# A change to a kernel

A Trainium2 kernel in raw Bass. Each change is traced through the code before it is run; then its result is given, and at the end why.

## The inputs

From the reference program:

~~~python
D_MODEL = 1024
BATCH = 1
SEQ = 256
DEPTH = 2
DEC_BATCH = 1
DEC_SEQ = 1024
PAST_LEN = 256
GRID_W = 64
N_HEADS = 16
HEAD_DIM = D_MODEL // N_HEADS
WIN_H = 8
WIN_W = 16
Q_BW = WIN_W
KEY_BW = 2 * WIN_W
CTX_QBLOCK = 128
D_FF = ((8 * D_MODEL // 3 + 255) // 256) * 256
N_BANDS = 16
PE_DIM = 1 + 2 * N_BANDS
FILT_W = 64
MOD_SHIFT = 0.05
DECAY_MIN = math.log(1e2) / 1.5
DECAY_MAX = math.log(1e2) / 0.3
N_HY = (DEPTH + 1) // 2
N_NA = DEPTH // 2
ALPHA = (2 * DEPTH) ** 0.25
BETA = (8 * DEPTH) ** -0.25
LN_EPS = 1e-5
kernel_name = "hyena_natten_deepnorm_dit_step"
_drawn_inputs = setup_inputs
def setup_inputs(seed: int = 0) -> dict:
    key = jax.random.key(seed)
    ks = iter(jax.random.split(key, 40))
    f32 = jnp.float32
    def nrm(shape, scale):
        return jax.random.normal(next(ks), shape, f32) * scale
    D = D_MODEL
    return {
        "x_prompt": nrm((BATCH, SEQ, D), 1.0),
        "x_sample": nrm((DEC_BATCH, DEC_SEQ, D), 1.0),
        "cache_k": nrm((DEC_BATCH, N_NA, N_HEADS, PAST_LEN, HEAD_DIM), 1.0),
        "cache_v": nrm((DEC_BATCH, N_NA, N_HEADS, PAST_LEN, HEAD_DIM), 1.0),
        "c": nrm((DEC_BATCH, D), 1.0),
        "c_ctx": nrm((D,), 1.0),
        "ada_w": nrm((DEPTH, D, 6 * D), 0.5 * D ** -0.5),
        "ada_b": nrm((DEPTH, 6 * D), 0.02),
        "ln1_g": 1.0 + nrm((DEPTH, D), 0.02),
        "ln1_b": nrm((DEPTH, D), 0.02),
        "ln2_g": 1.0 + nrm((DEPTH, D), 0.02),
        "ln2_b": nrm((DEPTH, D), 0.02),
        "ffn_w_in": nrm((DEPTH, D, 2 * D_FF), D ** -0.5),
        "ffn_w_out": nrm((DEPTH, D_FF, D), BETA * D_FF ** -0.5),
        "hy_w_in": nrm((N_HY, D, 3 * D), D ** -0.5),
        "hy_sconv_w": nrm((N_HY, 3, 3 * D), 3 ** -0.5),
        "hy_sconv_b": nrm((N_HY, 3 * D), 0.02),
        "hy_pe_w1": nrm((N_HY, PE_DIM, FILT_W), PE_DIM ** -0.5),
        "hy_pe_b1": nrm((N_HY, FILT_W), 0.02),
        "hy_pe_w2": nrm((N_HY, FILT_W, FILT_W), FILT_W ** -0.5),
        "hy_pe_b2": nrm((N_HY, FILT_W), 0.02),
        "hy_pe_w3": nrm((N_HY, FILT_W, 2 * D), FILT_W ** -0.5),
        "hy_sin_freq": 1.0 + nrm((N_HY, 2, FILT_W), 0.1),
        "hy_decay": jax.random.uniform(next(ks), (N_HY, 2 * D), f32, DECAY_MIN, DECAY_MAX),
        "hy_bias": nrm((N_HY, D), 1.0),
        "hy_w_out": nrm((N_HY, D, D), BETA * D ** -0.5),
        "na_w_qkv": nrm((N_NA, D, 3 * D), D ** -0.5),
        "na_rpb": nrm((N_NA, N_HEADS, 2 * WIN_H - 1, 2 * WIN_W - 1), 0.1),
        "na_w_out": nrm((N_NA, D, D), BETA * D ** -0.5),
    }
def setup_inputs(seed=0):
    import zlib
    import numpy as np
    out = dict(_drawn_inputs(seed))
    spreads = {}
    factors = {'cache_k': 8.0, 'cache_v': 7.547, 'na_rpb': 64.0}
    for name, (base, spread) in spreads.items():
        noise = np.random.default_rng([zlib.crc32(name.encode()), seed]).standard_normal(out[name].shape)
        drawn = base * np.exp(spread * noise) if base else spread * noise
        out[name] = __import__('jax').numpy.asarray(drawn.astype(out[name].dtype))
    for name, factor in factors.items():
        out[name] = (out[name] * factor).astype(out[name].dtype)
    return out
~~~

## The kernel

This version passes the check below. Parts that the changes do not touch are left out, as marked.

~~~python
import concourse.bass as bass
from concourse import mybir
from collections import namedtuple
from contextlib import ExitStack
import math
import numpy as np
F32 = mybir.dt.float32
F32R = mybir.dt.float32r
BF16 = mybir.dt.bfloat16
ALU = mybir.AluOpType
ACT = mybir.ActivationFunctionType
AX = mybir.AxisListType
# ... lines 13 to 20 left out
NH, HD = 16, 64
# ... lines 22 to 35 left out
def hyena_natten_step(nc, t):
    ctx = ExitStack()
    with ctx:
        names = [0]
        def sb(name, shape, dt=F32, where=ctx):
            names[0] += 1
            return where.enter_context(nc.sbuf_tensor(f"{name}_{names[0]}", shape, dt))
        def sem(name, where=ctx):
            names[0] += 1
            if where is ctx:
                return ctx.enter_context(nc.semaphore(f"{name}_{names[0]}"))
            handle = nc.alloc_semaphore(f"{name}_{names[0]}")
            stage_sems.append(handle)
            return handle
# ... lines 50 to 88 left out
        w_loaded = [sem("w_loaded0"), sem("w_loaded1")]
        w_hi, w_split, w_used = sem("w_hi"), sem("w_split"), sem("w_used")
        def at(c, i=None, n=0):
            return c if i is None or n == 0 else i * n + c
        def load_entry(sp, c, src, i=None, n=0, width=1024):
# ... lines 94 to 96 left out
        def split_hi(act, c, i=None, n=0, width=1024):
# ... lines 98 to 101 left out
            act.activation(wh[:, s, 0:width], raw[:, s, 0:width], ACT.Copy).then_inc(w_hi, 1)
# ... lines 103 to 119 left out
        def modulation(dve, done, layer, sc, sh, ln):
            m0 = layer * 48
            scale, shift = mod[:, m0 + sc * 8:m0 + sc * 8 + 8, :], mod[:, m0 + sh * 8:m0 + sh * 8 + 8, :]
            dve.tensor_scalar(aff[:, 0, :, :], scale, 1.0, None, ALU.add).then_inc(done, 1)
# ... lines 124 to 126 left out
            else:
                g = ln_p[:, ln, :].unsqueeze(2).to_broadcast([128, 8, 2])
                b = ln_p[:, ln + 1, :].unsqueeze(2).to_broadcast([128, 8, 2])
                dve.tensor_tensor(aff[:, 1, :, :], aff[:, 0, :, :], b, ALU.mult).then_inc(done, 1)
                dve.wait_ge(done, 2)
                dve.tensor_tensor(aff[:, 1, :, :], aff[:, 1, :, :], shift, ALU.add).then_inc(done, 1)
                dve.tensor_tensor(aff[:, 0, :, :], aff[:, 0, :, :], g, ALU.mult).then_inc(done, 1)
                dve.tensor_scalar(axs[:, :, :], ln_p[:, ln:ln + 2, :], ALPHA, None, ALU.mult).then_inc(done, 1)
# ... lines 135 to 137 left out
        with stage() as st:
# ... lines 139 to 160 left out
            negt = place("negt", REST + 16384, [128, 10])
            cvec = place("cvec", REST + 16448, [128, 8, 2])
            w1 = place("pe_w1", REST + 16512, [PE_DIM, FILT])
            w2 = place("pe_w2", REST + 16768, [FILT, FILT])
            fcol = place("fcol", REST + 17024, [FILT, 4])
            za = place("za", REST, [128, TOK])
            zb = place("zb", REST + 5120, [128, TOK])
            cb = place("silu_c", REST + 10240, [128, 2, 1024])
# ... lines 169 to 175 stand in the diff
            m_in, c_in, hdb_ok, mlp_mm, arg_ok, dve_s, hd_ok = [
                sem(n, st) for n in ("m_in", "c_in", "hdb_ok", "mlp_mm", "arg_ok", "dve_s", "hd_ok")]
            f_w = [sem(f"f_w{b}", st) for b in range(2)]
            g_out = [sem(f"g_out{b}", st) for b in range(4)]
            ag_in = [sem(f"ag_in{b}", st) for b in range(8)]
            x_in = [sem(f"x_in{k}", st) for k in range(KT)]
            dec_ok, pe_k, win_ok, ker_ok, pq_ok, ph_ok, pl_ok, dft, odd_ok, spec_ev, pe_c, mod_ok = [
                sem(n, st) for n in ("dec_ok", "pe_k", "win_ok", "ker_ok", "pq_ok", "ph_ok", "pl_ok", "dft", "odd_ok", "spec_ev",
                                 "pe_c", "mod_ok")]
            coef, xh_ok, xm_ok, xl_p, xl_v = [sem(n, st) for n in ("coef", "xh_ok", "xm_ok", "xl_p", "xl_v")]
# ... lines 186 to 194 stand in the diff
            def gbank(g):
                return pg[1][:, g % 2 * 512:g % 2 * 512 + 512]
            def basis_part(j, hl):
                return bas[j // 5][:, j % 5, hl, :]
            def made_in(s):
                q, j = s // 10, s % 10
                if q == 3 or j > 7:
                    return ()
# ... lines 203 to 211 left out
            def _(sp):
# ... lines 213 to 249 left out
                    sp.wait_ge(spec_ev, 1 + s + 1)
                    a = j // 2
                    for side, tile in enumerate((a, 4 + (a ^ 1)) if j < 8 else (8, 9)):
                        sp.dma_start(spec[tile, :, j % 2, 256 * q:256 * q + 256], gout[:, s % 4, side, :]).then_inc(g_out[s % 4], 16)
                    if s == 20:
                        load_entry(sp, ei, wsrc(ei))
                        load_entry(sp, ei + 1, wsrc(ei + 1))
                for b in range(4):
                    sp.wait_ge(g_out[b], 320)
# ... lines 259 to 265 stand in the diff
                load_ada(0)
                load_ada(1)
                for i in range(4):
                    for cc in range(2):
                        for role in range(3):
# ... lines 271 to 277 stand in the diff
                                sp.wait_ge(s_ok, i * 2 + (cc + 1))
# ... lines 279 to 286 stand in the diff
            def _(pool):
                pool.memset(meanw[:, :], 1.0 / D)
                pool.memset(eps[:, :], EPS)
                def basis_lo(j):
                    w = basis_width(j)
                    pool.wait_ge(w_hi, j + 1)
                    pool.tensor_tensor(basis_part(j, 1)[:, 0:w], raw[:, j % 2, 0:w], basis_part(j, 0)[:, 0:w].bitcast(F32),
                                       ALU.subtract).then_inc(w_split, 1)
                def pq_low(g):
# ... lines 296 to 307 left out
                        if g % 10:
                            pq_low(g - 1)
                        if g % 10 == 9:
                            pq_low(g)
                def x_low(k):
                    pool.wait_ge(xm_ok, k + 1)
                    pool.tensor_tensor(xk(k, 1), xr[k // 4][:, k % 4, 1, :], xk(k, 0).bitcast(F32),
                                       ALU.subtract).then_inc(xl_p, 1)
                split_lo(pool, ei)
# ... lines 317 to 325 stand in the diff
                    w = basis_width(j)
                    act.wait_ge(w_loaded[j % 2], 16 * (j // 2) + 16)
                    if j == 1:
                        act.wait_ge(pe_c, 16)
                    act.activation(basis_part(j, 0)[:, 0:w], raw[:, j % 2, 0:w], ACT.Copy).then_inc(w_hi, 1)
                def decay(q):
                    act.wait_ge(f_w[q % 2], 32 * (q // 2) + 32)
                    act.activation(dec[:, q % 2, :, :], dec[:, q % 2, :, :], ACT.Abs).then_inc(dec_ok, 1)
                    act.wait_ge(dec_ok, q + 1)
                def window(g):
                    if g >= 2:
                        act.wait_ge(pq_ok, g - 1)
                    act.activation(win[:, g % 2, :, :], dec[:, g // 10 % 2, :, :], ACT.Exp,
                                   scale=negt[:, g % 10:g % 10 + 1]).then_inc(win_ok, 1)
                def pq_high(g):
# ... lines 341 to 345 left out
                    act.activation(pq_h[g // 10 % 2][:, g % 10, :, :], pq[:, g % 2, :, :], ACT.Copy).then_inc(ph_ok, 1)
                def odd_half(s):
# ... lines 348 to 350 left out
                    act.activation(odd[:, s % 2, :], bank(s)[:, 256:512], ACT.Copy).then_inc(odd_ok, 1)
                def x_high(k):
# ... lines 353 to 357 left out
                    for p, (p0, p1) in enumerate(PARTS):
                        ins = act.activation(xk(k, 0)[:, p0:p1], xr[k // 4][:, k % 4, 1, p0:p1], ACT.Identity,
                                             scale=aff[:, 0, k, p:p + 1], bias=aff[:, 1, k, p:p + 1])
# ... lines 361 to 369 left out
                act.activation(hdb[:, 0, :], hd2[:, 0:128], ACT.Copy).then_inc(hd_ok, 1)
                act.activation(hdb[:, 1, :], hd2[:, LS:LS + 128], ACT.Copy).then_inc(hd_ok, 1)
# ... lines 372 to 392 left out
                        split_hi(act, ei + j)
                    odd_half(s)
                    if q == 3:
                        for k in X_AFTER.get(j, ()):
                            x_high(k)
                def high(i, cc, r):
                    b0, b1, src = TR[r]
                    act.wait_ge(tr, 1 + i * 6 + (3 * cc + r + 1))
# ... lines 401 to 406 stand in the diff
                    for cc in range(2):
# ... lines 408 to 415 stand in the diff
                                dst = za
                            elif role == 1:
                                act.wait_ge(x0_out, 1 + i * 32 + 16 * cc)
                                dst = zb
                            else:
                                act.wait_ge(s_out, i * 32 + (16 * cc + 16))
                                act.wait_ge(fold, i * 2 + (cc + 1))
                                dst = zb
# ... lines 424 to 430 stand in the diff
                dve.wait_ge(m_in, 64)
                for layer, (b, q) in enumerate(((0, 2), (1, 3))):
                    dve.wait_ge(mlp_mm, layer + 1)
                    dve.tensor_scalar(arg[:, :], ps_mlp[0:FILT, 0:TOK], fcol[:, b:b + 1],
                                      fcol[:, q:q + 1], ALU.add, ALU.mult).then_inc(dve_s, 1)
                    dve.wait_ge(dve_s, 5 * layer + 1)
                    dve.tensor_scalar(cyc[:, :], arg[:, :], 1.0 / (2 * math.pi), MAGIC, ALU.mult,
                                      ALU.add).then_inc(dve_s, 1)
# ... lines 439 to 441 left out
                    dve.scalar_tensor_tensor(arg[:, :], cyc[:, :], -TWO_PI_HI, arg[:, :], ALU.mult,
                                             ALU.add).then_inc(dve_s, 1)
                    dve.wait_ge(dve_s, 5 * layer + 4)
                    dve.scalar_tensor_tensor(arg[:, :], cyc[:, :], -TWO_PI_LO, arg[:, :], ALU.mult,
                                             ALU.add).then_inc(dve_s, 1)
# ... lines 447 to 452 left out
                dve.sem_inc(conv, 1)
                dve.sem_inc(tl_ok, 1)
                def generate(g):
# ... lines 456 to 458 left out
                    dve.scalar_tensor_tensor(ker, ker, 0.05, gbank(g), ALU.add, ALU.mult).then_inc(ker_ok, 1)
# ... lines 460 to 462 left out
                    dve.tensor_tensor(pq[:, g % 2, 0, :], win[:, g % 2, 0, :], win[:, g % 2, 1, :], ALU.add)
                    dve.tensor_tensor(pq[:, g % 2, 1, :], win[:, g % 2, 0, :], win[:, g % 2, 1, :],
                                      ALU.subtract).then_inc(pq_ok, 1)
                def combine(s):
# ... lines 467 to 471 left out
                    dve.tensor_tensor(gout[:, s % 4, 0, :], even, odd[:, s % 2, :], ALU.add)
                    if j % 2 == 0:
                        ins = dve.tensor_tensor(gout[:, s % 4, 1, :], even, odd[:, s % 2, :], ALU.subtract)
                    else:
                        ins = dve.scalar_tensor_tensor(gout[:, s % 4, 1, :], even, -1.0, odd[:, s % 2, :], ALU.mult, ALU.add)
                    ins.then_inc(spec_ev, 1)
                def x_low(k):
                    dve.wait_ge(xh_ok, k + 1)
                    r = xr[k // 4][:, k % 4, 1, :]
                    for p, (p0, p1) in enumerate(PARTS):
                        ins = dve.tensor_scalar(r[:, p0:p1], r[:, p0:p1], aff[:, 0, k, p:p + 1], aff[:, 1, k, p:p + 1],
                                                ALU.mult, ALU.add)
# ... lines 484 to 489 left out
                for s in range(40):
# ... lines 491 to 493 left out
                    if s == 20:
                        dve.wait_ge(pe_c, 16)
                        dve.tensor_tensor(mod[:, 0:16, :], pa[:, 0:32].rearrange("p (a b) -> p a b", b=2),
                                          adab[:, 0:16].unsqueeze(2).to_broadcast([128, 16, 2]), ALU.add).then_inc(mod_ok, 1)
                        dve.wait_ge(mod_ok, 1)
                        modulation(dve, coef, 0, SC1, SH1, None)
                    combine(s)
                    if q == 3:
                        for k in X_AFTER.get(j, ()):
                            x_low(k)
                def low(i, cc, r):
                    b0, b1, src = TR[r]
                    dve.wait_ge(th_ok, i * 6 + (3 * cc + r + 1))
# ... lines 507 to 529 stand in the diff
                            for n, (p0, p1) in enumerate(PARTS):
                                ins = dve.scalar_tensor_tensor(z[:, p0 + 1:p1], src[:, p0:p1 - 1], w[:, 0, 0:1],
                                                               z[:, p0 + 1:p1], ALU.mult, ALU.add)
                            ins.then_inc(cst, 1)
                            dve.wait_ge(cst, i * 6 + (j + 1))
                            for n, (p0, p1) in enumerate(PARTS):
                                ins = dve.scalar_tensor_tensor(z[:, p0:p1 - 1], src[:, p0 + 1:p1], w[:, 0, 2:3],
                                                               z[:, p0:p1 - 1], ALU.mult, ALU.add)
                            ins.then_inc(conv, 1)
                            if role == 1:
                                dve.wait_ge(conv, 1 + i * 6 + (j + 1))
                                dve.tensor_tensor(zb[:, :], zb[:, :], za[:, :], ALU.mult).then_inc(s_ok, 1)
                                dve.wait_ge(s_ok, i * 2 + (cc + 1))
                                for p0, p1 in PARTS:
                                    h = (p1 - p0) // 2
                                    back = zb[:, p1 - 1:p0 + h - 1:-1]
# ... lines 546 to 558 stand in the diff
                                              adab[:, 16:40].unsqueeze(2).to_broadcast([128, 24, 2]), ALU.add)
            @block.tensor
            def _(pe):
                def early_tile(m):
                    if m == 0:
                        pe.wait_ge(hd_ok, 1)
                    w = adw[m // 8][:, m % 8, :]
                    pe.wait_ge(ag_in[m // 2], 16)
                    for k in range(8):
                        last = pe.matmul(pa[:, 2 * m:2 * m + 2], w[:, k * 128:k * 128 + 128], silc[:, k, :],
# ... lines 569 to 624 left out
                def transposes(r):
                    b0, b1, dst = TR[r]
                    for b in range(b0, b1):
                        last = pe.transpose(dst[:, (b - b0) * 128:(b - b0) * 128 + 128], za[:, b * 128:b * 128 + 128],
                                            ident[:, :])
                    last.then_inc(tr, 1)
                for i in range(4):
                    for cc in range(2):
# ... lines 633 to 655 stand in the diff
        w0 = e0
        with stage() as st:
            base = (nc.sbuf_base + 31) // 32 * 32
            sb("arena_c", [128, 25600], F32, st)
            def place(name, at_byte, shape, dt=F32):
                return nc.alloc_sbuf_tensor_at(f"{name}_c", shape, dt, offset=base + at_byte).ap()
            ib_h = place("ib_hi", 0, [128, 18, 512], F32R)
            ib_l = place("ib_lo", 36864, [128, 18, 512], F32R)
# ... lines 664 to 672 left out
            g_in, y_out = [sem("g_in0", st), sem("g_in1", st)], [sem("y_out0", st), sem("y_out1", st)]
            pr_ok, y_ok = sem("pr_ok", st), sem("y_ok", st)
            b_in, bh_ok, bl_ok, sx_in, an_ok, yp_ok, ya, yb2, g_ok, ah_ok, al_ok = [
                sem(n, st) for n in ("b_in", "bh_ok", "bl_ok", "sx_in", "an_ok", "yp_ok", "ya", "yb", "g_ok", "ah_ok", "al_ok")]
            sx_in = [sx_in, sem("sx_in1", st)]
# ... lines 678 to 724 left out
            def _(pool):
                for f in range(10):
                    for hf in range(2):
                        pool.wait_ge(pr_ok, 2 * f + hf + 1)
                        pool.tensor_tensor(yb[:, hf, 0, :], yb[:, hf, 0, :], pr[:, 0, :], ALU.add)
# ... lines 730 to 741 left out
            def _(act):
                for f in range(10):
# ... lines 744 to 747 left out
                    if f < 5:
                        act.wait_ge(b_in, 16 * f + 16)
                        act.activation(piece(ib_h, f), raw_piece(f), ACT.Copy).then_inc(bh_ok, 1)
# ... lines 751 to 755 left out
                for c in range(8):
                    for j in range(3):
# ... lines 758 to 760 left out
                        if j == 1:
# ... lines 762 to 765 left out
                            act.activation(an[:, :], pi[c % 2][:, 512:1024], ACT.Copy).then_inc(an_ok, 1)
                        if j == 2:
                            act.activation(yt[:, LS:TOK], pi[c % 2][:, 1024:1280], ACT.Copy).then_inc(yp_ok, 1)
                    act.wait_ge(g_ok, c + 1)
                    act.activation(a_h[:, c, :], yt[:, :], ACT.Copy).then_inc(ah_ok, 1)
            @block.vector
            def _(dve):
                for f in range(10):
                    dve.wait_ge(w_used, ef0 + min(f, 8) + 1)
                    for hf in range(2):
# ... lines 776 to 782 left out
                        dve.tensor_tensor(yb[:, hf, 0, :], p, gsl[:, hf, 0, :], ALU.mult)
                        dve.tensor_tensor(pr[:, 0, :], m, gsl[:, hf, 1, :], ALU.mult)
                        dve.tensor_tensor(yb[:, hf, 1, :], m, gsl[:, hf, 0, :], ALU.mult)
                        dve.tensor_tensor(pr[:, 1, :], p, gsl[:, hf, 1, :], ALU.mult).then_inc(pr_ok, 1)
# ... lines 787 to 795 left out
                for c in range(8):
# ... lines 797 to 800 left out
                    dve.tensor_tensor(yt[:, 0:512], sym, an[:, :], ALU.add)
# ... lines 802 to 805 left out
                    dve.scalar_tensor_tensor(yt[:, :], sx[:, c % 2, 0:TOK], hb_p[:, c:c + 1],
                                             yt[:, :], ALU.mult, ALU.add).then_inc(yb2, 1)
                    dve.wait_ge(yb2, c + 1)
                    dve.tensor_tensor(yt[:, :], yt[:, :], sx[:, c % 2, TOK:2 * TOK], ALU.mult).then_inc(g_ok, 1)
# ... lines 810 to 813 left out
            def _(pe):
# ... lines 815 to 833 left out
                for c in range(8):
                    out = pi[c % 2]
                    for j in range(3):
# ... lines 837 to 839 left out
                        elif j == 0:
# ... lines 841 to 854 left out
        NORM = namedtuple("NORM", "units ends prod acc sq s2_ok s1_ok stat cst sd rc dg bc xc xn hi xm_ok lo")
        ORDER = (2, 0, 1)
        def stage_rest(layer, e0):
# ... lines 858 to 860 left out
            with stage() as st:
# ... lines 862 to 868 left out
                cb = place("silu_c", 40960, [128, 2, 1024])
# ... lines 870 to 881 left out
                acc_a = sb("ada_acc", [128, 10, 2], F32, st)
                pg = [st.enter_context(nc.psum_tensor(f"ps_r{layer}{g}", [128, 1536], F32)) for g in range(2)]
                px = st.enter_context(nc.psum_tensor(f"ps_x{layer}", [128, 1024], F32))
                x_in = [sem(f"x_in{k}", st) for k in range(KT)]
                xs_ok, coef1, coef2, xa_ok, y_out = [sem(n, st) for n in ("xs_ok", "coef1", "coef2", "xa_ok", "y_out")]
                silu, gated, hh_ok, hl_ok, out_mm, out_ok = [
                    sem(n, st) for n in ("silu", "gated", "hh_ok", "hl_ok", "out_mm", "out_ok")]
                cb_in, cb_ok, aw_in, ad_ok, aw_in2, ad_ok2, md_ok, md_r = [
                    sem(n, st) for n in ("cb_in", "cb_ok", "aw_in", "ad_ok", "aw_in2", "ad_ok2", "md_ok", "md_r")]
                aw_in = [aw_in, sem("aw_in1", st)]
# ... lines 892 to 895 left out
                n1, n2 = [NORM(u, e, *[sem(f"n{v}_{f}", st) for f in NORM._fields[2:]])
# ... lines 897 to 915 left out
                def _(sp):
# ... lines 917 to 919 left out
                    def load_ada(n):
                        if n >= 2:
                            sp.wait_ge(ad_ok, 2 * n - 2)
                        sp.dma_start((aw, aw2)[n % 2][:, :], t["ada_t"][24 + n, :, :]).then_inc(aw_in[n % 2], 16)
# ... lines 924 to 928 left out
                    if layer == 0:
                        sp.dma_start(cb0[:, :, :], t["crow"]).then_inc(cb_in, 16)
                        load_ada(0)
                        load_ada(1)
                    for m in range(7):
                        load_entry(sp, e0 + 3 + m, wsrc(e0 + 3 + m - wsh))
                        if layer == 0 and 1 <= m <= 3:
                            load_ada(2 * m)
                            load_ada(2 * m + 1)
# ... lines 938 to 940 left out
                    def step_in(i, e, r):
                        for j in range(4):
                            load_entry(sp, e + 2 + j, wsrc(at(e + 2 + j - wsh, r, 12)), r, 12)
                            if layer == 0 and r is None and j == 1:
                                sp.wait_ge(n1.stat, 3)
                                sp.dma_start(cb[:, :, :], t["crow"]).then_inc(cb_in, 16)
                                sp.wait_ge(ad_ok, 16)
                                sp.dma_start(aw[:, :], t["ada_t"][32, :, :]).then_inc(aw_in2, 16)
                            elif layer == 0 and r is not None:
# ... lines 950 to 952 left out
                                elif j < 3:
# ... lines 954 to 975 left out
                def _(pe):
                    def stat(ln, ci):
                        c0, c1 = CHUNKS[ORDER[ci]]
                        tiles = width(ci) // 128
# ... lines 980 to 984 left out
                        for v, s in enumerate((s1, s2)):
                            for n in range(tiles):
                                o = 512 + 2 * (v * tiles + n)
# ... lines 988 to 995 left out
                    def out_unit(m, ci):
# ... lines 997 to 1009 left out
                        last.then_inc(w_used if ci == 2 else n1.prod, 1)
# ... lines 1011 to 1057 left out
                    def last_unit(m, ci):
# ... lines 1059 to 1069 left out
                        last.then_inc(w_used if ci == 2 and m % 4 == 3 else n2.prod, 1)
# ... lines 1071 to 1083 left out
                def _(act):
# ... lines 1085 to 1097 left out
                    def modulate(ln, ci, ks):
                        c0, c1 = CHUNKS[ORDER[ci]]
                        p = int(c0 >= LS)
                        for k in ks:
                            q = 8 * ci + k
                            act.wait_ge(ln.xn, q + 1)
                            act.activation(a_h[:, k, c0:c1], xt[:, k, c0:c1], ACT.Identity,
                                           scale=aff[:, 0, k, p:p + 1], bias=aff[:, 1, k, p:p + 1]).then_inc(ln.hi, 1)
                            if q >= 2:
                                act.wait_ge(ln.lo, q - 1)
                            act.activation(xm[:, q % 2, 0:c1 - c0], xt[:, k, c0:c1], ACT.Identity,
                                           scale=aff[:, 0, k, p:p + 1], bias=aff[:, 1, k, p:p + 1]).then_inc(ln.xm_ok, 1)
                    def final(ci, ks):
                        c0, c1 = CHUNKS[ORDER[ci]]
                        for k in ks:
                            act.wait_ge(n2.xn, 8 * ci + k + 1)
                            act.activation(xt[:, k, c0:c1], xt[:, k, c0:c1], ACT.Identity, scale=ln_p[:, 4 * layer + 2, k:k + 1],
                                           bias=ln_p[:, 4 * layer + 3, k:k + 1]).then_inc(xa_ok, 1)
                    for k in range(KT):
                        act.wait_ge(x_in[k], 16)
                        if layer == 0:
                            act.activation(xt[:, k, :], xt[:, k, :], ACT.Copy, scale=ALPHA).then_inc(xs_ok, 1)
                        else:
                            act.activation(xt[:, k, :], xt[:, k, :], ACT.Identity, scale=axs[:, 0, k:k + 1],
# ... lines 1122 to 1124 left out
                    if layer == 0:
                        act.wait_ge(cb_in, 16)
                        act.activation(cb0[:, :, :], cb0[:, :, :], ACT.Silu).then_inc(cb_ok, 1)
# ... lines 1128 to 1149 left out
                    def step_in(i, e, r):
                        for k in range(2):
# ... lines 1152 to 1157 left out
                            act.activation(hh[:, i % 2, k, :], sg[:, :], ACT.Copy).then_inc(hh_ok, 1)
                            split_hi(act, e + 3 + 2 * k, r, 12)
                            if r is None:
                                for n in range(4 * k, 4 * k + 4):
                                    act.activation(xt[:, n, :], xt[:, n, :], ACT.Identity, scale=axs[:, 0, n:n + 1],
                                                   bias=axs[:, 1, n:n + 1]).then_inc(xa_ok, 1)
                                if layer == 0 and k == 0:
                                    act.wait_ge(cb_in, 32)
                                    act.activation(cb[:, :, :], cb[:, :, :], ACT.Silu).then_inc(cb_ok, 1)
# ... lines 1167 to 1190 left out
                def _(pool):
                    def add_x(ln, m, ci):
# ... lines 1193 to 1195 left out
                        if m:
# ... lines 1197 to 1200 left out
                            pool.tensor_tensor(s1[:, c0:c1], prev, xt[:, m, c0:c1], ALU.add).then_inc(ln.s1_ok, 1)
                    def low(ln, ci, ks):
                        c0, c1 = CHUNKS[ORDER[ci]]
                        for k in ks:
                            q = 8 * ci + k
                            pool.wait_ge(ln.hi, q + 1)
                            pool.wait_ge(ln.xm_ok, q + 1)
                            pool.tensor_tensor(a_l[:, k, c0:c1], xm[:, q % 2, 0:c1 - c0], a_h[:, k, c0:c1].bitcast(F32),
                                               ALU.subtract).then_inc(ln.lo, 1)
# ... lines 1210 to 1218 left out
                    low(n1, 0, range(4))
                    add_x(n1, 7, 1)
                    low(n1, 0, range(4, 8))
                    add_x(n1, 6, 2)
                    split_lo(pool, ef)
                    low(n1, 1, range(4))
                    add_x(n1, 7, 2)
                    split_lo(pool, ef + 1)
                    low(n1, 1, range(4, 8))
                    low(n1, 2, range(8))
# ... lines 1229 to 1239 left out
                    for ci in range(3):
                        for m in range(8):
# ... lines 1242 to 1244 left out
                            if ci and m >= 4 and not last_layer:
                                low(n2, ci - 1, range(2 * m - 8, 2 * m - 6))
                    if not last_layer:
                        low(n2, 2, range(8))
                @block.vector
                def _(dve):
                    def accumulate(ln, m, ci):
# ... lines 1252 to 1256 left out
                        else:
                            dve.wait_ge(ln.prod, sum(u not in ln.ends for u in ln.units[:n + 1]))
                        tile = layer * 48 + (G1 if ln is n1 else G2) * 8 + m
                        dve.scalar_tensor_tensor(xt[:, m, c0:c1], bank(n, c1 - c0), mod[:, tile, p:p + 1],
                                                 xt[:, m, c0:c1], ALU.mult, ALU.add).then_inc(ln.acc, 1)
                    def add_square(ln, m, ci):
# ... lines 1263 to 1265 left out
                        if m:
# ... lines 1267 to 1269 left out
                            dve.tensor_tensor(s2[:, c0:c1], s2[:, c0:c1], sq[:, a % 2, 0:c1 - c0],
                                              ALU.add).then_inc(ln.s2_ok, 1)
                    def variance(ln, ci):
# ... lines 1273 to 1276 left out
                        dve.tensor_tensor(cv[:, 0:w], cm[:, 0:w], cm[:, 0:w], ALU.mult).then_inc(ln.cst, 1)
# ... lines 1278 to 1281 left out
                    def inverse(ln, ci):
                        w = width(ci) // 64
                        tiles = w // 2
# ... lines 1285 to 1289 left out
                        dve.scalar_tensor_tensor(diag[:, 0:tiles, :], ident[:, :].unsqueeze(1).to_broadcast([128, tiles, 128]),
                                                 float(D), cr[:, 0:w:2].unsqueeze(2).to_broadcast([128, tiles, 128]),
                                                 ALU.mult, ALU.mult).then_inc(ln.dg, 1)
                    def normalise(ln, ci, k0):
# ... lines 1294 to 1301 left out
                        for k in (k0, k0 + 1):
                            dve.wait_ge(ln.xc, 8 * ci + k + 1)
                            dve.tensor_tensor(xt[:, k, c0:c1], xt[:, k, c0:c1], px[:, 512:512 + c1 - c0],
                                              ALU.mult).then_inc(ln.xn, 1)
                    def ada_row(n, w, vec, done, r=None):
                        for q in range(2):
                            if n or q or r is not None:
                                dve.wait_ge(done, at(2 * n + q + (r is not None), r, 20))
                            dve.tensor_tensor_reduce(out=px[:, :], in0=w[:, :], in1=vec[:, q, :], scale=1.0, scalar=0.0,
                                                     op0=ALU.mult, op1=ALU.add,
                                                     accum_out=acc_a[:, n, q:q + 1]).then_inc(done, 1)
# ... lines 1313 to 1315 left out
                    for m in range(6):
# ... lines 1317 to 1321 left out
                        if layer == 0 and 1 <= m <= 4:
                            for n in (2 * m - 2, 2 * m - 1):
                                if n == 0:
                                    dve.wait_ge(cb_ok, 1)
                                dve.wait_ge(aw_in[n % 2], 16 * (n // 2) + 16)
                                ada_row(n, (aw, aw2)[n % 2], cb0, ad_ok)
                    dve.wait_ge(xs_ok, KT)
                    if layer == 0:
                        dve.wait_ge(ad_ok, 16)
                        dve.tensor_tensor(mod[:, 40:48, :], acc_a[:, 0:8, :],
                                          adab[:, 40:48].unsqueeze(2).to_broadcast([128, 8, 2]), ALU.add).then_inc(md_ok, 1)
# ... lines 1333 to 1352 left out
                    def step_in(i, e, r):
                        for k in range(2):
                            if layer == 0 and r is not None:
                                if i == 1 and k == 0:
                                    dve.wait_ge(cb_ok, 2)
                                for n in ((0, 1, 2), (3, 4))[k]:
                                    n += 5 * (i - 1)
                                    dve.wait_ge(aw_in2, at(16 * n + 16, r, 160))
                                    ada_row(n, aw, cb, ad_ok2, r)
                                if i == 2 and k == 1:
                                    dve.wait_ge(ad_ok2, at(21, r, 20))
                                    tiles = bass.ds(at(48, r, 10), 10)
                                    dve.tensor_tensor(mod[:, tiles, :], acc_a[:, :, :],
                                                      adab[:, tiles].unsqueeze(2).to_broadcast([128, 10, 2]),
                                                      ALU.add).then_inc(md_r, 1)
                            dve.wait_ge(w_used, at(e + 2 * k + 2, r, 12))
                            dve.wait_ge(silu, at(2 * i + k + 1, r, 4))
                            dve.tensor_tensor(sg[:, :], sg[:, :], pg[1][:, 0:TOK], ALU.mult).then_inc(gated, 1)
                    def step_out(i, e, r):
# ... lines 1372 to 1375 left out
                        for m in range(8):
# ... lines 1377 to 1382 left out
                            for p, (p0, p1) in enumerate(PARTS):
                                ins = dve.scalar_tensor_tensor(xt[:, m, p0:p1], pg[m % 2][:, p0:p1], gate[:, p:p + 1],
                                                               xt[:, m, p0:p1], ALU.mult, ALU.add)
# ... lines 1386 to 1407 left out
        def stage_qkv(e0):
            with stage() as st:
# ... lines 1410 to 1418 left out
                c_in, z_out = [[sem(f"{n}{j}", st) for j in range(2)] for n in ("c_in", "z_out")]
                ch_ok, cl_ok, c_out, zf_ok, zh_ok, zl_ok, v_mm, vh_ok, vl_ok, vf_ok = [
                    sem(n, st) for n in ("ch_ok", "cl_ok", "c_out", "zf_ok", "zh_ok", "zl_ok", "v_mm", "vh_ok", "vl_ok", "vf_ok")]
                v_out = [sem("v_out0", st), sem("v_out1", st)]
# ... lines 1423 to 1502 left out
                def _(act):
                    act.sem_inc(z_out[0], 1)
                    act.sem_inc(z_out[1], 1)
                    for n in range(4):
                        act.wait_ge(c_in[n % 2], 16 * (n // 2) + 16)
                        act.activation(vwh[:, n, :], zf[:, n % 2, 0:1024], ACT.Copy).then_inc(ch_ok, 1)
                    def tile(i, j, kind):
# ... lines 1510 to 1516 left out
                        act.activation(zf[:, j, :], pg[j][:, 0:TOK], ACT.Copy,
                                       scale=1.0 if kind else -HD ** -0.5).then_inc(zf_ok, 1)
                        act.wait_ge(zf_ok, i * 2 + (n + 1))
                        if kind == 0:
                            act.activation(blocked(zh[:, j, 0:LS]), zf[:, j, 0:LS].rearrange("p (r j c) -> p r j c", j=4, c=16),
                                           ACT.Copy)
                            act.activation(zh[:, j, LS:TOK], zf[:, j, LS:TOK], ACT.Copy).then_inc(zh_ok, 1)
                        else:
                            act.activation(zh[:, j, :], zf[:, j, :], ACT.Copy).then_inc(zh_ok, 1)
# ... lines 1526 to 1534 left out
                    for k in range(KT):
                        c = EV + k
                        act.wait_ge(w_loaded[c % 2], 16 * (c // 2) + 16)
                        act.activation(vwh[:, k, :], raw[:, c % 2, :], ACT.Copy).then_inc(w_hi, 1)
                    tile(3, 0, 1)
                    tile(3, 1, 1)
                    for n in range(20):
# ... lines 1542 to 1548 left out
                        elif m >= 2 and h == 0:
                            act.wait_ge(v_out[m % 2], 16 * (m // 2))
                        act.activation(zv[m % 2][:, 4 * h:4 * h + 4, 0, :],
                                       pv[h][:, :].rearrange("p (n d) -> p n d", d=128), ACT.Copy).then_inc(vh_ok, 1)
                        if m >= 8:
                            act.activation(zf[:, m % 2, 512 * h:512 * h + 512], pv[h][:, :], ACT.Copy).then_inc(vf_ok, 1)
# ... lines 1555 to 1611 left out
        with stage() as st:
# ... lines 1613 to 1628 left out
            kq_in = [sem("kq_in0", st), sem("kq_in1", st)]
            b_in = [sem("bias_in0", st), sem("bias_in1", st)]
            v_in = [sem(f"v_in{n}", st) for n in range(6)]
            m_in, mk_ok, bm_ok, turn, turn_v = [sem(n, st) for n in ("m_in", "mk_ok", "bm_ok", "turn", "turn_v")]
            s_mm, sm_ok, p_exp, rr_ok, pn_ok = [sem(n, st) for n in ("s_mm", "sm_ok", "p_exp", "rr_ok", "pn_ok")]
            tl_mm, tc_mm, hl_ok, hc_ok, ll_ok, lc_ok, pv_mm, oh_ok, ol_ok = [
                sem(n, st) for n in ("tl_mm", "tc_mm", "hl_ok", "hc_ok", "ll_ok", "lc_ok", "pv_mm", "oh_ok", "ol_ok")]
# ... lines 1636 to 1679 left out
            def _(sp):
# ... lines 1681 to 1695 left out
                def load_v(pair, n):
# ... lines 1697 to 1701 left out
                    elif n == 4:
# ... lines 1703 to 1816 left out
            def _(act):
                def exps(i, u):
                    p, q = pb[:, u % U % 3, 0:width(u)], stat[:, u % 4, :]
                    act.wait_ge(sm_ok, unit_at(i, u + 1))
                    act.activation(p, p, ACT.Exp, scale=-1.0, bias=q[:, 0:1], accum_out=q[:, 1:2]).then_inc(p_exp, 1)
                def high_local(i, u):
# ... lines 1823 to 1825 left out
                    act.activation(p_loc(pth, u), ps_l[u % 2][:, 0:384].rearrange("p (b n) -> p b n", n=128),
                                   ACT.Copy).then_inc(hl_ok, 1)
                def high_ctx(i, g):
# ... lines 1829 to 1831 left out
                    act.activation(p_ctx(pth, g), ps_c[:, :].rearrange("p (b n) -> p b n", n=128),
                                   ACT.Copy).then_inc(hc_ok, 1)
                def out_high(i, g):
                    act.wait_ge(pv_mm, group_at(i, PV0 + g + 1))
                    dst, src = views(a_h, i, g)
                    act.activation(dst, src, ACT.Copy).then_inc(oh_ok, 1)
                def prologue():
                    for n in range(2):
                        act.wait_ge(m_in, 16 * n + 16)
                        act.activation(mask[:, :, :].rearrange("p a b -> p (a b)")[:, 1152 * n:1152 * n + 1152],
                                       pb[:, :, :].rearrange("p a b -> p (a b)")[:, 0:1152], ACT.Copy).then_inc(mk_ok, 1)
# ... lines 1843 to 1860 left out
            def _(pool):
# ... lines 1862 to 1874 left out
                def norm(i, u):
# ... lines 1876 to 1878 left out
                    pool.tensor_scalar(p, p, stat[:, u % 4, 2:3], 1.0, ALU.mult, ALU.mult).then_inc(pn_ok, 1)
# ... lines 1880 to 1895 left out
            def _(dve):
                def minima(i, u):
# ... lines 1898 to 1907 left out
                    dve.tensor_tensor_reduce(out=pb[:, u % U % 3, 0:w], in0=ps_s[u % 2][:, 0:w], in1=bm[:, u % 2, 0:w],
                                             scale=1.0, scalar=3.0e38, op0=ALU.add, op1=ALU.min,
                                             accum_out=stat[:, u % 4, 0:1]).then_inc(sm_ok, 1)
# ... lines 1911 to 1956 left out
def host_layout(inputs):
# ... lines 1958 to 1971 left out
    conv = np.concatenate([g["hy_sconv_w"][0], g["hy_sconv_b"]], 0).reshape(4, 3, 8, 128)[:, [1, 2, 0]]
    conv = conv.transpose(3, 2, 1, 0).reshape(128, 96)
    ln = np.stack([g[n][l] for l in range(2) for n in ("ln1_g", "ln1_b", "ln2_g", "ln2_b")]).reshape(8, 8, 128)
    out["par"] = np.concatenate([conv, ln.transpose(2, 0, 1).reshape(128, 64), cols(g["hy_bias"][0]),
# ... lines 1976 to 2027 left out
    def tiles(w):
        return w.reshape(8, 128, -1, 128).transpose(2, 1, 0, 3).reshape(-1, 128, 1024)
    w_in = tiles(g["hy_w_in"][0]).reshape(3, 8, 128, 1024)[[1, 2, 0]].transpose(1, 0, 2, 3).reshape(24, 128, 1024)
    def ffn(l):
        inn = tiles(g["ffn_w_in"][l]).reshape(2, FC, 2, 128, 1024).transpose(1, 2, 0, 3, 4).reshape(FC, 4, 128, 1024)
# ... lines 2033 to 2038 left out
    out["w_all"] = np.concatenate([np.stack(filt), w_in, np.stack(fwd), tiles(g["hy_w_out"][0]), ffn(0),
                                   tiles(w_qkv[:, :2 * D]), w_qkv[:, 2 * D:].reshape(8, 128, 1024),
                                   tiles(g["na_w_out"][0]), ffn(1)])
# ... lines 2042 to 2075 left out
~~~

## The check

Each version is built for the chip and then run in the instruction-level simulator with its race detector on. The run must end, and the outputs must be finite and agree with the reference within bounds. A version can fail by a data race, a semaphore race, a deadlock, NaN or inf, wrong values, a read of memory that it has not written, or a refusal by the build. The simulator fills memory that was never written with NaN and refuses most reads of bytes that still belong to an earlier tile.

## Change 1, to the kernel above

~~~diff
--- before.py
+++ after.py
@@ -169,7 +169,7 @@
             acc_a = place("ada_acc", REST + 18432, [128, 24, 2])
             tail = [place(f"t_tail{b}", base_a + 40960 * b, [128, 10, D]) for b in range(2)]
             awr = [tail[b][:, 0:8, 896:1024] for b in range(2)]
-            junk = tail[0][:, 0:8, 768:896]
+            prod = [tail[b][:, 0:8, 768:896] for b in range(2)]
             pg = [st.enter_context(nc.psum_tensor(f"ps_in{g}", [128, 1536], F32)) for g in range(2)]
             pt = st.enter_context(nc.psum_tensor("ps_tr", [128, 512], F32))
             pa = st.enter_context(nc.psum_tensor("ps_ad", [128, 512], F32))
@@ -186,9 +186,10 @@
             z_ok, conv, cst, s_ok, fold, tr, th_ok, tl_ok, s_out, x0_out, a_in, cb_in, cb_ok, ad_ok = [
                 sem(n, st) for n in ("z_ok", "conv", "cst", "s_ok", "fold", "tr", "th_ok", "tl_ok", "s_out", "x0_out",
                                  "a_in", "cb_in", "cb_ok", "ad_ok")]
+            ad_p = sem("ad_p", st)
             a_in = [a_in, sem("a_in1", st)]
             block = st.enter_context(nc.Block())
-            TR = ((0, 4, pt), (4, 8, pt), (8, 10, pa))
+            TR = ((0, 4, pt), (4, 8, pa), (8, 10, pt))
             ps_mlp = pg[1]
             def bank(s):
                 return pg[0][:, s % 3 * 512:s % 3 * 512 + 512]
@@ -259,7 +260,7 @@
                 sp.sem_inc(x0_out, 1)
                 def load_ada(n):
                     if n >= 2:
-                        sp.wait_ge(ad_ok, 2 * n - 2)
+                        sp.wait_ge(ad_p, 2 * n - 2)
                     sp.dma_start(awr[n % 2], t["ada_t"][n, :, :].rearrange("p (a k) -> p a k", k=128)).then_inc(a_in[n % 2], 16)
                 sp.wait_ge(dft, 40)
                 sp.dma_start(cb[:, :, :], t["crow"]).then_inc(cb_in, 16)
@@ -271,7 +272,7 @@
                             j = 3 * cc + role
                             load_entry(sp, ei + 2 + j, wsrc(i * 6 + (ei + 2 + j)), i, 6)
                             if i < 3:
-                                for n in ((2, 3), (4,), ())[role]:
+                                for n in ((2,), (3, 4), (5,))[role]:
                                     if 8 * i + 4 * cc + n < 24:
                                         load_ada(8 * i + 4 * cc + n)
                             if role == 2:
@@ -279,8 +280,6 @@
                                 sp.dma_start(s_d[i * 2 + cc, :, :], zb[:, :]).then_inc(s_out, 16)
                         sp.wait_ge(conv, 1 + i * 6 + (3 * cc + 3))
                         sp.dma_start(x0_d[i * 2 + cc, :, :], zb[:, :]).then_inc(x0_out, 16)
-                        if 8 * i + 4 * cc + 5 < 24:
-                            load_ada(8 * i + 4 * cc + 5)
                 sp.wait_ge(s_out, 128)
                 sp.wait_ge(x0_out, 1 + 128)
             @block.gpsimd
@@ -317,9 +316,21 @@
                 split_lo(pool, ei + 1)
                 for k in range(0, KT, 2):
                     x_low(k)
+                def ada_products(n):
+                    if n == 0:
+                        pool.wait_ge(cb_ok, 1)
+                    pool.wait_ge(a_in[n % 2], 16 * (n // 2) + 16)
+                    for q in range(2):
+                        if n:
+                            pool.wait_ge(ad_ok, 2 * n + q - 1)
+                        pool.tensor_tensor(prod[q], awr[n % 2], cb[:, q, :].rearrange("p (a k) -> p a k", k=128),
+                                           ALU.mult).then_inc(ad_p, 1)
                 for i in range(4):
                     for j in range(6):
                         split_lo(pool, ei + 2 + j, i, 6)
+                        if i < 3:
+                            for n in ((0, 1), (2,), (3,))[j % 3]:
+                                ada_products(8 * i + 4 * (j // 3) + n)
             @block.scalar
             def _(act):
                 def basis_hi(j):
@@ -401,6 +412,10 @@
                     act.activation(t_h[:, b0:b1, slice(i * 256 + 128 * cc, i * 256 + 128 * cc + 128)],
                                    src[:, 0:128 * (b1 - b0)].rearrange("p (b c) -> p b c", c=128),
                                    ACT.Copy).then_inc(th_ok, 1)
+                def ada_sums(n):
+                    for q in range(2):
+                        act.wait_ge(ad_p, 2 * n + q + 1)
+                        act.activation(prod[q], prod[q], ACT.Copy, accum_out=acc_a[:, n, q:q + 1]).then_inc(ad_ok, 1)
                 act.wait_ge(cb_in, 16)
                 act.activation(cb[:, :, :], cb[:, :, :], ACT.Silu).then_inc(cb_ok, 1)
                 for i in range(4):
@@ -408,8 +423,16 @@
                         for role in range(3):
                             j = 3 * cc + role
                             split_hi(act, ei + 2 + j, i, 6)
+                            if i < 3:
+                                for n in ((), (0, 1), (2,))[role]:
+                                    ada_sums(8 * i + 4 * cc + n)
+                                if role == 0 and cc + i:
+                                    ada_sums(8 * i + 4 * cc - 1)
+                            elif j == 0:
+                                ada_sums(23)
                             if role == 2:
                                 high(i, cc, 0)
+                                high(i, cc, 1)
                             act.wait_ge(w_used, i * 6 + (ei + j + 1))
                             if role == 0:
                                 act.wait_ge(tr, 1 + i * 6 + 3 * cc)
@@ -424,7 +447,6 @@
                             tile = conv_p[:, i * 6 + j:i * 6 + j + 1, :]
                             act.activation(dst[:, :], pg[j % 2][:, 0:TOK], ACT.Identity,
                                            scale=tile[:, 0, 1:2], bias=tile[:, 0, 3:4]).then_inc(z_ok, 1)
-                        high(i, cc, 1)
                         high(i, cc, 2)
             @block.vector
             def _(dve):
@@ -507,23 +529,13 @@
                     cs = slice(i * 256 + 128 * cc, i * 256 + 128 * cc + 128)
                     dve.tensor_tensor(t_l[:, b0:b1, cs], src[:, 0:128 * (b1 - b0)].rearrange("p (b c) -> p b c", c=128),
                                       t_h[:, b0:b1, cs].bitcast(F32), ALU.subtract).then_inc(tl_ok, 1)
-                def ada_rows(tiles):
-                    for n in tiles:
-                        if n == 0:
-                            dve.wait_ge(cb_ok, 1)
-                        dve.wait_ge(a_in[n % 2], 16 * (n // 2) + 16)
-                        for q in range(2):
-                            if n or q:
-                                dve.wait_ge(ad_ok, 2 * n + q)
-                            dve.tensor_tensor_reduce(out=junk, in0=awr[n % 2], in1=cb[:, q, :].rearrange("p (a k) -> p a k", k=128),
-                                                     scale=1.0, scalar=0.0, op0=ALU.mult, op1=ALU.add,
-                                                     accum_out=acc_a[:, n, q:q + 1]).then_inc(ad_ok, 1)
                 for i in range(4):
                     for cc in range(2):
                         for role in range(3):
                             j = 3 * cc + role
                             if role == 2:
                                 low(i, cc, 0)
+                                low(i, cc, 1)
                             z, src = (za, zb, zb)[role], pg[j % 2]
                             w = conv_p[:, i * 6 + j:i * 6 + j + 1, :]
                             dve.wait_ge(z_ok, i * 6 + (j + 1))
@@ -546,13 +558,7 @@
                                     dve.tensor_tensor(za[:, p0:p0 + h], zb[:, p0:p0 + h], back, ALU.add)
                                     ins = dve.tensor_tensor(za[:, p0 + h:p1], zb[:, p0:p0 + h], back, ALU.subtract)
                                 ins.then_inc(fold, 1)
-                            if i < 3 and role < 2:
-                                n = 8 * i + 4 * cc
-                                ada_rows(range(n, n + 2) if role == 0 else range(n + 2, n + 3))
-                        low(i, cc, 1)
                         low(i, cc, 2)
-                        if i < 3:
-                            ada_rows(range(8 * i + 4 * cc + 3, 8 * i + 4 * cc + 4))
                         if i == 3 and cc == 0:
                             dve.wait_ge(ad_ok, 48)
                             dve.tensor_tensor(mod[:, 16:40, :], acc_a[:, :, :],
@@ -633,23 +639,21 @@
                         for role in range(3):
                             j = 3 * cc + role
                             pe.wait_ge(w_split, i * 6 + (ei + j + 1))
-                            if j >= 2:
+                            if i * 6 + j >= 2:
                                 pe.wait_ge(conv, 1 + i * 6 + (j - 1))
-                            elif role < 2:
-                                pe.wait_ge(conv, 1 + i * 6)
                             for k in range(KT):
                                 if j == 0:
                                     x_done(pe, k)
                                 if role == 2 and k == 7:
                                     pe.wait_ge(fold, i * 2 + (cc + 1))
-                                    pe.wait_ge(tl_ok, 1 + i * 6 + (3 * cc - 1))
+                                    pe.wait_ge(tl_ok, 1 + i * 6 + 3 * cc)
                                     transposes(0)
+                                    transposes(1)
                                 last = products(pe, ei + j, [(k, xk(k, 0), xk(k, 1), pg[j % 2])], CHUNKS,
                                                 k == 0, k == KT - 1)
                                 if k == KT - 1:
                                     last.then_inc(w_used, 1)
                         pe.wait_ge(tl_ok, 1 + i * 6 + (3 * cc + 1))
-                        transposes(1)
                         transposes(2)
         e0 = E_FILT + E_IN
         ef0, e0 = e0, e0 + E_FWD
~~~

### Trace

1. The hunks in order.
 - `junk` (tail[0], columns 768:896) becomes `prod[0..1]`, the same columns of tail[0] and tail[1].
 - New semaphore `ad_p`. `TR` becomes pt, pa, pt.
 - SP: `load_ada` waits on `ad_p`, and the loads are regrouped by role.
 - Pool: `ada_products` is added after the splits.
 - ACT: `ada_sums` is added, and `high(i, cc, 1)` moves before the role 2 z write.
 - DVE: `ada_rows` is removed, and `low(i, cc, 1)` moves forward.
 - PE: the `conv` wait is rewritten, the `tl_ok` wait is raised by 1, and `transposes(1)` joins `transposes(0)`.

2. Legality. `pool.tensor_tensor(prod[q], awr[n % 2], cb[:, q, :]...)` has three SBUF operands of [128,8,128], and Pool must avoid PSUM. The sum is `ACT.Copy` with `accum_out` of [128,1]. The Trainium skill's page on activation tables says the accumulator output adds the fp32 results along the free dimension and works the same whichever table is read. 8x128 gives the 1024 terms that were reduced before. The operands are legal.

3. Which rows are covered? Pool: roles 0, 1, 2 take base+(0,1), (2), (3), with base 8i+4cc. ACT: base 0 takes 0,1 in role 1 and 2 in role 2; row 3 falls in the next role 0 through `8 * i + 4 * cc - 1`. At i=2, cc=1 it sums 19, 20, 21, 22, and row 23 comes at i=3, j=0. SP: 0,1 first, then 2 / 3,4 / 5, then 6 / 7,8 / 9. At base 20 it loads 22, then 23, and 24 fails `< 24`. All three queues run 0..23 in order, so `ad_ok` ends at 48, which DVE awaits before `mod[:, 16:40, :]`.

4. Handshake counts. Product (n,0) waits ad_ok 2n-1, reached by sum (n-1,0). Product (n,1) waits 2n, reached by sum (n-1,1). For n=1 these are 1 and 2; for n=12, 23 and 24; for n=23, 45 and 46. The sum waits ad_p 2n+q+1, exactly its own product. `load_ada(n)` waits 2n-2, both products of n-2: row 2 waits 2, row 23 waits 44. Each `a_in` parity therefore has one load in flight. No prod or awr slot is overwritten early.

5. Can SP, Pool and ACT lock one another?
 - i=0, j=0: SP issues entry ei+2, then waits for product 0, which needs that split, `cb_ok` and row 0, all already issued. Pool stops in product 1 until sum 0.
 - ACT reaches sum 0 in role 1 after split_hi(ei+3), whose load SP issues after row 2. PE j=0 and j=1 use ei and ei+1, already split, so ACT's `w_used` wait clears even if two weight slots exist.
 - Role 1: sum 0 frees product 1, which feeds sum 1 and load 3. Product 2 then feeds load 4.
 - Role 2: SP's load 5 waits ad_p 8, product 3, which needs sum 2. That sum precedes `high` in ACT, so it does not need the `s_out` DMA that SP issues later.
 - j=3: load 6 waits 10, product 4, needing sum 3; ACT runs it after split_hi(ei+5), whose load came first.
 - i=2, j=4: load 23 waits product 21, which needs sum 20 in ACT's same role, after a split whose entry SP has issued.
 - No cycle appears. The body of `load_entry` is left out.

6. Is memory under prod[1] free at first? Product 0 waits `cb_ok`; that follows `cb_in`, issued after `sp.wait_ge(dft, 40)`. awr[1], in the same tail[1] rows, is loaded under the same gate. The declarations of the overlaid buffers are left out, but the printed lines put prod[1] under the gate that releases its neighbour columns. acc_a is first written still later.

7. Is prod free when transposed results arrive? A `t_h`/`t_l` slice at i=3, cc=0 is 768:896, the prod columns if tail overlays them. Until i=2, cc=1 the slices stop at 768. Sum 23 is in ACT's i=3, j=0 body, ahead of high(3,0,0), with z, fold and `tr` waits between. DVE's low waits `th_ok` from an ACT instruction later than sum 23; the skill's TensorE page calls ACT strict FIFO, and a chain of waits runs through z_ok, fold and tr. The awr columns 896:1024 are written at i=3, cc=1; product 23 was already awaited by ACT. No overlap is unordered.

8. PSUM pt and pa. `transposes(0)` and `(1)` wait `tl_ok` 1+6i+3cc: 1 at the start, 4 for cc=1, 7 for i=1, meaning every earlier low is done, the last reader of pt (r=2) included. `transposes(2)` rewrites pt after 1+6i+3cc+1, which is low 0; low 0 itself waits `th_ok` of high 0, so both readers are gone. pa takes four blocks, 512 columns, exactly one bank. While PE fills pa, ACT and DVE may read pt, another bank. low 1 on pa and high 2 on pt are separate too. The old pa contents are read by DVE at s=20, before the fold that PE awaits.

9. Does the transpose order stall? ACT high 0 and high 1 now wait tr +1 and +2 before z(2). PE issues both after `fold`, which comes from role 1, so z(2) is not needed. DVE low 0 and 1 wait only for these highs. PE then runs k=7, `w_used` rises, and transposes(2) needs low 0 only. ACT high 2 and DVE low 2 follow. The next za write waits tr 1+6i+3cc, all three transposes. This closes.

10. The `conv` wait. Unit u=6i+j reuses pg[j%2] after unit u-2, whose completion makes conv 1+(u-1). At i=1: j=0 waits 6 (unit 4 done), j=1 waits 7 (unit 5 done). At i=3, j=0 the wait is 18, unit 16. For i=0, j=0,1 the old wait was conv>=1, met by `dve.sem_inc(conv, 1)` before generation began, so removing it loses no order against later spectral readers.

11. Removed DVE waits. `cb_ok` and `a_in` moved to Pool with their reads, and the `ad_ok` self-waits became the handshake in step 4. `ad_ok` now has ACT as its sole incrementer and `ad_p` has Pool, so no wait can be met by mixed increments.

12. Weighing: no fault was found. The riskiest access is the in-place sum 23 in prod against the i=3, cc=0 transposed slice; it is closed by ada_sums(23) standing at `elif j == 0`, before the chain of z, fold and `tr` waits that high(3,0,0) waits on, and by low's `th_ok` wait. The remaining doubt lies in left-out overlay and slot lines. The forecast is a pass.

Verdict before the run: it passes the check (chance of passing: 84 in 100).

### Result

The version passed the check. It also gave the right result on a Trainium2 chip.

## Why change 1 passed

A near version deadlocked:

~~~text
DeadlockException: Deadlock detected!
simulate(): machine quiescent with 20 timeline(s) still parked — deadlock:
  core 0 I-1055: parked on SemWait { wait: SyncWait { sync_type: semaphore, id: 101, ant_name: Some("w_loaded1_15"), wait_mode: sem_ge_imm, wait_value: Some(112), wait_reg: None }, receive_overhead_ns: 4 }
  core 0 I-1856: parked on SemWait { wait: SyncWait { sync_type: semaphore, id: 151, ant_name: Some("z_ok_66"), wait_mode: sem_ge_imm, wait_value: Some(2), wait_reg: None }, receive_overhead_ns: 7 }
[cut]
~~~

From that version to this one:

~~~diff
--- before.py
+++ after.py
@@ -273,5 +273,5 @@
                             load_entry(sp, ei + 2 + j, wsrc(i * 6 + (ei + 2 + j)), i, 6)
                             if i < 3:
-                                for n in ((2, 3), (4,), (5,))[role]:
+                                for n in ((2,), (3, 4), (5,))[role]:
                                     if 8 * i + 4 * cc + n < 24:
                                         load_ada(8 * i + 4 * cc + n)
~~~

The easiest break is a cycle through SP's in-order program. The rule comes from the code: `load_ada(n)` blocks SP until `ad_p` reaches `2 * n - 2`, so no weight load that this wait depends on may stand behind it on SP.

Load 3 waits for `ad_p` 4, both products of row 1. Product (1,0) waits for `ad_ok` 1, given by sum (0,0). ACT runs that sum in role 1, after `split_hi` of entry `ei + 3`. In this version `((2,), (3, 4), (5,))[role]` puts load 3 in role 1, behind `load_entry` for `ei + 3`. Role 0 holds only load 2, whose `ad_p` 2 comes from row 0's products, which need no sum.

The near version's `((2, 3), (4,), (5,))[role]` puts load 3 in role 0. SP then waits on a sum that waits on a weight load SP has not issued. The message fits: `w_loaded1` 112 equals `16 * (c // 2) + 16` for odd entry 13, likely `ei + 3` (`ei` is not printed), and `z_ok` 2 is DVE waiting for i=0, j=1. The rest of the parked list is cut, so SP and Pool parked are read from the code, not from the message. The passing version ran correctly in the simulator and on the chip; the near version on a chip is not run.

The trace in hindsight. Step 5 decided it: it puts sum 0 in role 1 after the split of `ei + 3` and lets load 3 follow, which is exactly the placement the near version breaks. Steps 3 and 4 supply the counts it needs, and they recount correctly: row 3 waits for `ad_p` 4, row 23 for 44. 

Step 5 assumed the left-out body of `load_entry`; steps 6 and 7 rested on left-out lines: the buffers that share `tail`'s memory, and the declarations of `t_h` and `t_l` (`tail` itself is printed). The simulator pass with the race detector settles those doubts for this build. Step 12 named the in-place sum 23 as riskiest, while the near run shows the tightest place was SP's load order in role 0.

To carry over. When reduction work is split across Pool and ACT with a handshake, check for each blocking wait in the DMA-issuing queue that every load needed to reach its increment is issued earlier on that same queue, starting with the first trip.
